# A change to a kernel

A Trainium2 kernel in raw Bass. Each change is traced through the code before it is run; then its result is given, and at the end why.

## The inputs

From the reference program:

~~~python
D_MODEL = 1024
BATCH = 1
SEQ = 512
DEPTH = 2
DEC_BATCH = 8
DEC_SEQ = 1
PAST_LEN = 2048
PAGE_SIZE = 128
MIX_HALF = D_MODEL // 2
SC_WIDTH = MIX_HALF
SC_K = 3
GLA_HEADS = 4
GLA_DV = MIX_HALF // GLA_HEADS
GLA_DK = GLA_DV // 2
GLA_RANK = 16
GLA_TAU = 16.0
GLA_CHUNK = 16
FOX_HEADS = 8
FOX_HD = MIX_HALF // FOX_HEADS
Q_BLOCK = 128
FOX_BIAS_LO = 3.0
FOX_BIAS_HI = 12.0
CF_WIDTH = MIX_HALF
CF_K = 31
D_FF = ((8 * D_MODEL + 3 * 256 - 1) // (3 * 256)) * 256
DN_ALPHA = (2 * DEPTH) ** 0.25
DN_BETA = (8 * DEPTH) ** -0.25
EPS = 1e-5
AB_SPLITS = (SC_WIDTH, SC_WIDTH, SC_WIDTH, GLA_HEADS * GLA_DK, GLA_HEADS * GLA_DK, GLA_HEADS * GLA_DV, GLA_HEADS * GLA_DV, GLA_RANK)
CD_SPLITS = (FOX_HEADS * FOX_HD, FOX_HEADS * FOX_HD, FOX_HEADS * FOX_HD, FOX_HEADS, CF_WIDTH, CF_WIDTH)
F32 = jnp.float32
kernel_name = 'hybrid_conv_gla_fox_conformer_step'
~~~

The reference program's inputs, by name, type and shape:

~~~text
x_prompt: float32 [1, 512, 1024]
x_sample: float32 [8, 1, 1024]
state_conv_a: float32 [8, 2, 512]
state_gla: float32 [8, 4, 64, 128]
cache_k: float32 [160, 128, 8, 64]
cache_v: float32 [160, 128, 8, 64]
cache_logf: float32 [160, 128, 8]
state_conv_d: float32 [8, 30, 512]
page_table: int32 [8, 16]
ab_w_in: float32 [1024, 3088]
ab_conv_w: float32 [3, 512]
gla_w_gate2: float32 [16, 256]
gla_b_gate: float32 [256]
gla_norm_g: float32 [128]
ab_w_out: float32 [1024, 1024]
cd_w_in: float32 [1024, 2568]
fox_b_f: float32 [8]
cf_conv_w: float32 [31, 512]
cf_conv_b: float32 [512]
cf_ln_g: float32 [512]
cf_ln_b: float32 [512]
cd_w_out: float32 [1024, 1024]
ffn_w_in: float32 [2, 1024, 5632]
ffn_w_out: float32 [2, 2816, 1024]
ln_g: float32 [2, 2, 1024]
ln_b: float32 [2, 2, 1024]
~~~

## The kernel

This version passes the check below. Parts that the changes do not touch are left out, as marked.

~~~python
from contextlib import ExitStack
import numpy as np
import concourse.bass as bass
from concourse import mybir
F32 = mybir.dt.float32
F32R = mybir.dt.float32r
BF16 = mybir.dt.bfloat16
I32 = mybir.dt.int32
ALU = mybir.AluOpType
ACT = mybir.ActivationFunctionType
AX = mybir.AxisListType.X
P = 128
D = 1024
KD = D // P
TP = 512
TS = 8
T = TP + TS
HT = T // 2
TX = T + 2
# ... lines 20 to 36 left out
RAW = 4
SPLIT = 2
# ... lines 39 to 55 left out
CONST_AT = {"ident": 0, "ones": 128, "later": 256, "scan": 384, "pick": 896, "causal": 904, "rows": 1032, "batch": 1040}
CONST_COLS = 904 + 128 + 8 + 4
IMASK_COLS = LEVELS * 64 + 128
def bass_hybrid_step(nc, A, O):
    with ExitStack() as ctx:
# ... lines 61 to 63 left out
        def sem(name):
            return ctx.enter_context(nc.semaphore(name))
# ... lines 66 to 71 left out
        SLOT = HALF_KF * P
        raw = at("raw", [P, RAW, SLOT], o_w)
        wh = at("wh", [P, SPLIT, SLOT], o_w + RAW * SLOT * 4, F32R)
        wl = at("wl", [P, SPLIT, SLOT], o_w + (RAW + SPLIT) * SLOT * 4, F32R)
# ... lines 76 to 98 left out
        q_wide = keep("q_wide", [P, 2, 4 * 34])
# ... lines 100 to 155 left out
        U_PAD = CF_TAPS - 1
        U_ROW = U_PAD + TP
        upad_flat = at("upad_flat", [P, 4 * U_ROW + TS], o_z + CD_A * TB)
        upad = upad_flat[:, 0:4 * U_ROW].rearrange("p (t n) -> p t n", t=4)
        o_k = o_z + TILES_CD * TB + 384
        assert (4 * U_ROW + TS) * 4 <= 4 * TB + 384
        pages = at("pages", [P, 4, 4, 512], o_k)
        o_d = o_k + 32768
        squares_d = at("squares_d", [P, 4, T], o_z + CD_A * TB)
        conv_hi = at("conv_hi", [P, 4, T], o_z + CD_A * TB, F32R)
        conv_lo = at("conv_lo", [P, 4, T], o_z + CD_GATE * TB, F32R)
        fox_hi = at("fox_hi", [P, 4, T], o_k, F32R)
        fox_lo = at("fox_lo", [P, 4, T], o_z + CD_Q * TB, F32R)
        lf_later = at("lf_later", [P, PAGES, 64], o_d)
        w_f = at("w_f", [P, 32 * KD + P], o_z + CD_K * TB)
        frow = [at(f"frow{i}", [P, T], o) for i, o in enumerate((o_gate_t, o_gate_t + TB, o_d + 8448, o_d + 8448 + TB,
                                                                 o_d + 8448 + 2 * TB))]
        left_rows = at("left_rows", [P, TP], o_gate_t, BF16)
        right_rows = [at("right_rows0", [P, TP], o_gate_t + TB, BF16), at("right_rows1", [P, TP], o_d + 8448 + TB, BF16)]
        first_part = at("first_part", [P, TP], o_gate_t + 2 * TP, BF16)
        second_part = at("second_part", [P, TP], o_gate_t + TB + 2 * TP, BF16)
        s_all = at("s_all", [P, NB, 8, PAGES + 1], o_d)
        decay = at("decay", [P, NB, 8, PAGES], o_d + 4352)
        prod_d = at("prod_d", [P, 4, TS, 31], o_d + 4352)
        p_blocks = at("p_blocks", [P, 2, PAGES, 32], o_lf_pages)
        o_rows = o_d + 8448 + 3 * TB
        assert o_rows + 2048 <= o_z + zone
        score_rows = at("score_rows", [P, 512], o_rows)
        vtok2 = at("vtok2", [P, GC, 512], o_xs)
        prob = at("prob", [P, 2, 2, 512], o_xs + 8192)
        prob_t = at("prob_t", [P, 2, 2, 512], o_xs + 16384)
        v_rows = at("v_rows", [P, 512], o_xs + 24576)
        conv_state = at("conv_state", [P, 4, TS, U_PAD], o_xs + 26624)
# ... lines 189 to 195 stand in the diff
        w_landed = [sem(f"w_landed{i}") for i in range(RAW)]
        w_rounded = sem("w_rounded")
        w_rest = sem("w_rest")
        slot_used = sem("slot_used")
        x_hi = sem("x_hi")
        x_split = sem("x_split")
        acc_free = [sem(f"acc_free{i}") for i in range(2)]
        dve_own = sem("dve_own")
        act_own = sem("act_own")
        setup = sem("setup")
        ln_first = sem("ln_first")
        ln_guess = sem("ln_guess")
        ln_part = sem("ln_part")
        ln_added = sem("ln_added")
        ln_middle = sem("ln_middle")
        ln_squared = sem("ln_squared")
        ln_sum = sem("ln_sum")
        ln_centered = sem("ln_centered")
        ln_sq = sem("ln_sq")
        ln_var = sem("ln_var")
        ln_veps = sem("ln_veps")
        ln_std = sem("ln_std")
        ln_scaled = sem("ln_scaled")
        ln_out = sem("ln_out")
        ln_sq_added = sem("ln_sq_added")
        gb_hi, gb_split = sem("gb_hi"), sem("gb_split")
        gate_scaled, up_scaled, wgb_ready = sem("gate_scaled"), sem("up_scaled"), sem("wgb_ready")
        cd_scaled, cd_done = sem("cd_scaled"), sem("cd_done")
        gate_ready = sem("gate_ready")
        half_done = sem("half_done")
        hid_ready = sem("hid_ready")
        hid_hi = sem("hid_hi")
        hid_split = sem("hid_split")
# ... lines 229 to 234 left out
        w_first_hi, w_first_lo, wr_rounded, wr_rest = (sem(n) for n in ("w_first_hi", "w_first_lo", "wr_rounded", "wr_rest"))
# ... lines 236 to 253 left out
        later_in = sem("later_in")
        page_in = [sem(f"page_in{i}") for i in range(4)]
        lf_in = sem("lf_in")
        pages_free = sem("pages_free")
        s_ready_all, m_diag, m_cast, s_shifted, p_all, l_part, l_sum, pv_all = (
            sem(n) for n in ("s_ready_all", "m_diag", "m_cast", "s_shifted", "p_all", "l_part", "l_sum", "pv_all"))
        u_ready, d_tap, d_sampled, y_cd = (sem(n) for n in ("u_ready", "d_tap", "d_sampled", "y_cd"))
        m_part, m_rows, r_ready, past_copied, l_copied = (
            sem(n) for n in ("m_part", "m_rows", "r_ready", "past_copied", "l_copied"))
        cv_mean, cv_centered, cv_sq, cv_var, cv_taken, cv_std, cv_scaled, cv_out = (
            sem(n) for n in ("cv_mean", "cv_centered", "cv_sq", "cv_var", "cv_taken", "cv_std", "cv_scaled", "cv_out"))
        block = ctx.enter_context(nc.Block())
        PH = {}
        s0 = t0 = 0
        for name, slots, tiles in (("ab_in", 24, 24), ("ab_out", 8, 16), ("f0_in", 44, 44), ("f0_out", 16, 8),
                                   ("cd_in", 20, 20), ("cd_out", 8, 16), ("f1_in", 44, 44), ("f1_out", 16, 8)):
            PH[name] = (s0, slots, t0, tiles)
            s0, t0 = s0 + slots, t0 + tiles
        SLOTS = s0
        BLOCKS = {"f0_out": HALF_KF, "f1_out": HALF_KF}
        def halves(ap):
            return ap.rearrange("p (h n) -> p h n", h=2)
        @block.sync
        def _(sp):
            def weights(name, i):
                for j in range(RAW):
                    weight_slot(name, i, j)
            def weight_slot(name, i, j, first=False):
                if not first:
                    sp.wait_ge(w_rest, PH[name][0] + 4 * i + j + 1 - RAW)
                src = A["w_" + name][bass.ds(4 * i + j, 1)].rearrange("o p n -> p (o n)")
                sp.dma_start(raw[:, j, 0:BLOCKS.get(name, KD) * P], src).then_inc(w_landed[j], 16)
            for h in range(2):
                sp.dma_start(raw[:, 0, 512 * h:512 * h + 512], A["w_ab_in"][0, :, 512 * h:512 * h + 512]).then_inc(w_first_in[h], 16)
# ... lines 288 to 294 stand in the diff
            weight_slot("ab_in", 0, 2, first=True)
            weight_slot("ab_in", 0, 3, first=True)
            sp.dma_start(con[:], A["consts"]).then_inc(con_in, 16)
            sp.dma_start(imask[:], A["imask"]).then_inc(state_in, 16)
            sp.dma_start(table[:], A["table"]).then_inc(state_in, 16)
            sp.dma_start(conv_a_state[:], A["conv_a_state"]).then_inc(state_in, 16)
            sp.dma_start(gla_s0[:], A["gla_state"]).then_inc(state_in, 16)
            with sp.Fori(1, 6) as i:
                weights("ab_in", i)
            with sp.Fori(0, 2) as i:
                weights("ab_out", i)
            sp.wait_ge(table_clamped, 1)
            with sp.Fori(0, NB) as i:
                weights("f0_in", i)
                for g in range(PAGES):
                    if g % 8 == 0:
                        ids = nc.values_load_multi_w_load_instructions(
                            table[0:1, bass.ds(i * PAGES + g, 8)], engines=(mybir.EngineType.SP,),
                            min_val=0, max_val=PHYS - 1, skip_runtime_bounds_check_because=CLAMPED)[1]
                    sp.dma_start(lf_pages[:, g, bass.ds(i, 1), :].rearrange("p o h -> p (o h)"),
                                 A["cache_logf"][bass.ds(ids[g % 8], 1)].rearrange("o p h -> p (o h)")).then_inc(lf_in, 16)
            with sp.Fori(NB, 11) as i:
                weights("f0_in", i)
            with sp.Fori(0, 4) as i:
                weights("f0_out", i)
            for i in range(2):
                weights("cd_in", i)
            sp.dma_start(w_f[:], A["w_f"]).then_inc(par_in, 16)
            def page_ids(n):
                return nc.values_load_multi_w_load_instructions(
                    table[0:1, bass.ds(n, PAGES)], engines=(mybir.EngineType.SP,), min_val=0, max_val=PHYS - 1,
                    skip_runtime_bounds_check_because=CLAMPED)[1]
            def page_slot(cache, ids, count):
                sp.wait_ge(pages_free, count + 1)
                s = used_slot[0] % 4
                used_slot[0] += 1
                for g in range(4):
                    sp.dma_start(pages[:, s, g, :], cache[bass.ds(ids[4 * s + g], 1)].rearrange("o p n -> p (o n)"))\
                      .then_inc(page_in[s], 16)
            used_slot = [0]
            def weights_and_keys(i, name, k):
                for j in range(4):
                    if j % 2 == 0:
                        ids = page_ids((i - 1) * 32 + 16 * (j // 2))
                    for h in range(2):
                        page_slot(A["cache_kt"], ids, (i - 1) * 8 + (2 * j + h))
                    if name == "cd_in" or j < SPLIT:
                        weight_slot(name, k, j)
            with sp.Fori(1, 4) as i:
                weights_and_keys(i, "cd_in", i + 1)
            weights_and_keys(4, "cd_out", 0)
            def values(b):
                ids = page_ids(b * PAGES)
                for s in range(4):
                    page_slot(A["cache_v"], ids, b * 4 + (32 + s))
            values(0)
            sp.wait_ge(slot_used, SPLIT + PH["cd_in"][0] + TILES_CD)
            sp.dma_start(conv_state[:], A["conv_d_state"]).then_inc(state_in, 16)
            with sp.Fori(1, NB) as b:
# ... lines 354 to 357 left out
            with sp.Fori(0, 11) as i:
                weights("f1_in", i)
            with sp.Fori(0, 4) as i:
                weights("f1_out", i)
            for first, behind in ((0, 2), (2, 4), (4, 6), (6, 7), (7, 8)):
                sp.wait_ge(ln_out, 3 * KD + behind)
                sp.dma_start(O["y"][:, first:behind, :], x[:, first:behind, :]).then_inc(y_sent, 16)
            sp.wait_ge(y_sent, 80)
            sp.wait_ge(out_sent, 16 * OUT_CD)
            sp.wait_ge(logf_sent, 16)
            sp.wait_ge(conv_sent, 16)
        @block.scalar
        def _(act):
# ... lines 371 to 375 left out
            def rounded(i4, n, j, b):
                act.wait_ge(w_landed[j], i4)
                act.wait_ge(slot_used, n + 1)
                nc.scalar.activation(wh[:, j % SPLIT, 0:b * P], raw[:, j, 0:b * P], ACT.Copy).then_inc(w_rounded, 1)
            def next_rounded(name, i, j, last):
# ... lines 381 to 387 left out
                rounded(group * 16 + 16, s + 4 * i + j + SPLIT, (j + SPLIT) % 4, b)
# ... lines 389 to 417 left out
            def split_rows(dst, src, k):
                nc.scalar.activation(dst[:, k, 0:T], src, ACT.Copy).then_inc(x_hi, 1)
            def scaled_and_rounded(name, idx, i, j):
                _, slots, t, tiles = PH[name]
# ... lines 422 to 425 left out
                if m == 0:
                    nc.scalar.activation(xh[:, :, T:TX], par[:, at:at + 16].rearrange("p (k c) -> p k c", c=2), ACT.Copy)\
                        .then_inc(gb_hi, 1)
                nc.scalar.activation(xh[:, m, 0:T], x[:, m, :], ACT.Copy, scale=par[:, at + 2 * m:at + 2 * m + 1])\
# ... lines 430 to 440 left out
            def halves_before_ln(name, idx, inside=None):
                s, _, t, _ = PH[name]
                at = PARAM_AT["ln_gb"] + 16 * LN_OF[idx]
                def of_tile(m):
                    act.wait_ge(acc_free[m % 2], (t + KD + m) // 2 + 2)
                    if m == 0:
                        if name == "ab_out":
                            act.wait_ge(out_sent, 16 * OUT_AB)
                        nc.scalar.activation(xh[:, :, T:TX], par[:, at:at + 16].rearrange("p (k c) -> p k c", c=2), ACT.Copy)\
                            .then_inc(gb_hi, 1)
                    nc.scalar.activation(xh[:, m, 0:T], x[:, m, :], ACT.Copy, scale=par[:, at + 2 * m:at + 2 * m + 1])\
# ... lines 452 to 495 left out
            def gated(name, idx):
# ... lines 497 to 502 left out
                def hidden(m, first=False):
                    act.wait_ge(hid_ready, m0 + m + 2)
                    nc.scalar.activation(hh[:, bass.ds(m, 1), :].rearrange("p o n -> p (o n)"), (up_0 if first else hid_t)[:], ACT.Copy)\
                        .then_inc(hid_hi, 1)
                def tile(i, j):
                    m = i * 2 + j // 2
                    if j % 2 == 0:
                        gate(m)
                    else:
                        hidden(m)
                def at_slot(i, j):
                    if i == 0 and j < 2:
                        squares(idx, j)
                    elif (i, j) == (0, 2):
                        deviation(idx)
                    elif (i, j) == (0, 3):
                        gate(0, first=True)
                        next_rounded(name, 1, 0, False)
                        hidden(0, first=True)
                        gate(1)
                    elif (i, j) == (1, 0):
                        hidden(1)
                        scaled_row(idx, 0)
                    elif (i, j) == (1, 1):
                        gate(2)
                        hidden(2)
                        scaled_row(idx, 1)
                    else:
                        tile(i, j)
                        m = 2 * i + j // 2
                        if j % 2 == 1 and m <= KD:
                            scaled_row(idx, m - 1)
                product(name, tile, head=(5, at_slot), ahead=(1, 0))
            act.wait_ge(slot_used, 1)
            act.wait_ge(setup, 1)
            nc.scalar.activation(own_c[:], eps_c[:], ACT.Copy)
            for k in range(KD):
                if k < 2:
# ... lines 541 to 550 stand in the diff
            act.wait_ge(con_in, 16)
            nc.scalar.activation(ident_b[:], ident, ACT.Copy)
            nc.scalar.activation(causal_b[:], con[:, 904:1032], ACT.Copy).then_inc(setup, 1)
            act.wait_ge(setup, 2)
            def level_exps(levels):
                for l in levels:
                    act.wait_ge(lv_diff, l + 1)
                    nc.scalar.activation(gdiff[:, l % 2], gdiff[:, l % 2], ACT.Exp, scale=1.0 / 16.0).then_inc(lv_exp, 1)
            def linear_attention(i):
                if i == 0:
                    act.wait_ge(z_sum, 1)
                    for t in range(2):
                        last = nc.scalar.activation(halves(zpre[:, t, :]), ps[:, 4 + 2 * t:6 + 2 * t, 0:HT], ACT.Identity,
                                                    bias=par[:, PARAM_AT["b_gate"] + t:PARAM_AT["b_gate"] + t + 1])
                    link(last)
                    link(nc.scalar.activation(zexp[:], zpre[:], ACT.Abs))
                    link(nc.scalar.activation(zexp[:], zexp[:], ACT.Exp, scale=-1.0))
                    nc.scalar.activation(zexp[:], zexp[:], ACT.Ln, bias=1.0).then_inc(z_log, 1)
                elif i == 1:
                    act.wait_ge(v_turned, 1)
                    for c in range(GC):
                        last = nc.scalar.activation(vtok[:, c, :], ps[:, 4 + c, :], ACT.Copy)
                    last.then_inc(v_tok, 1)
                    act.wait_ge(log_a, 1)
                    nc.scalar.activation(tiny[:].rearrange("p (a b) -> p a b", a=2), loga[:, :, TP:T], ACT.Exp,
                                         scale=1.0 / 16.0).then_inc(sam_decay, 1)
                    level_exps((0, 1))
                elif i == 2:
                    act.wait_ge(vsam_turned, 1)
                    nc.scalar.activation(vsam[:], ps[0:NB, 7, :], ACT.Copy).then_inc(vsam_copied, 1)
                elif i == 5:
                    for j in range(2):
                        act.wait_ge(acc_free[j], TILES_AB // 2 + 1)
                    nc.scalar.activation(pj[:, AB_G:AB_G + 4, :], pj[:, AB_G:AB_G + 4, :], ACT.Silu).then_inc(g_silu, 1)
            def exps_inside(i, j):
# ... lines 586 to 590 left out
                if (i, j) == (5, 0):
# ... lines 592 to 595 left out
                    nc.scalar.activation(sam_copy[:], ps[:, 6, :], ACT.Copy).then_inc(sam_rows, 1)
                elif (i, j) == (5, 1):
                    act.wait_ge(sam_o, 1)
                    act.wait_ge(kw_exp, 1)
                    for part in range(2):
                        last = nc.scalar.activation(
                            gla_o[:, :, TP + 4 * part:TP + 4 * part + 4].rearrange("p (a c) g -> p a g c", c=2),
                            ps[:, 7, 256 * part:256 * part + 256].rearrange("p (a g c) -> p a g c", a=2, g=4)[:, :, :, 0:2], ACT.Copy)
# ... lines 604 to 609 left out
            product("ab_in", inside=exps_inside, behind=linear_attention)
            act.wait_ge(kw_turned, 1)
            for c in range(GC):
                last = nc.scalar.activation(kwtok[:, c, :], ps[:, 6 + c // 2, 256 * (c % 2):256 * (c % 2) + 256], ACT.Copy)
            last.then_inc(kw_tok, 1)
            def outputs_of(two):
                act.wait_ge(o_sum, two + 1)
                for c in (2 * two, 2 * two + 1):
                    at_ = 256 * (c % 2)
                    last = nc.scalar.activation(gla_o[:, :, P * c:P * c + P].rearrange("p (a c) t -> p c a t", c=2),
                                                ps[:, 4 + 2 * two:6 + 2 * two, at_:at_ + 256].rearrange("p c (a t) -> p c a t", a=2), ACT.Copy)
# ... lines 621 to 649 left out
            def forget_parts(h):
                act.wait_ge(f_sum, 2 * h + 1)
                nc.scalar.activation(frow[1][:, HT * h:HT * h + HT], ps[:, 4, 0:HT], ACT.Copy).then_inc(f_read, 1)
# ... lines 653 to 666 left out
            def score_rows_of(part):
                act.wait_ge(pages_free, 16 * part + 20)
                act.wait_ge(kt_done, part)
                nc.scalar.activation(score_rows[:], ps[:, 5 + 2 * part, :], ACT.Copy).then_inc(ks_copied, 1)
# ... lines 671 to 682 left out
            def probabilities(n):
                w, b = P * (UNIT_TILES[n % 4] + 1), n % 2
                act.wait_ge(r_ready, n + 1)
                for h2 in range(2):
                    last = nc.scalar.activation(prob[:, b, h2, 0:w], prob[:, b, h2, 0:w], ACT.Copy,
# ... lines 688 to 721 left out
            def value_tokens(c):
                act.wait_ge(v_turned, c + 2)
                nc.scalar.activation(vtok2[:, c, :], ps[:, (2, 3, 4, 2)[c], :], ACT.Copy).then_inc(v_tok, 1)
            def turned_copy(n):
# ... lines 726 to 729 left out
                nc.scalar.activation(prob_t[:, n % 2, :, 0:w], ps[:, 2:4, 0:w], ACT.Copy).then_inc(pt_copied, 1)
# ... lines 731 to 748 left out
            def evacuate(pair):
                act.wait_ge(pv_done, 4 * pair + 4)
                nc.scalar.activation(pj2[:, CD_Q + pair, 0:TP], ps[:, 4, :], ACT.Copy).then_inc(o_evac, 1)
# ... lines 752 to 782 left out
        def _(pool):
            def rest(n, j, b):
                pool.wait_ge(w_rounded, n + 1)
                nc.gpsimd.tensor_tensor(wl[:, j % SPLIT, 0:b * P], raw[:, j, 0:b * P],
                                        wh[:, j % SPLIT, 0:b * P].bitcast(F32), ALU.subtract).then_inc(w_rest, 1)
# ... lines 788 to 795 left out
            def product(name, tile=None, peeled=1, behind=None):
                n = PH[name][1] // 4
                start = 0
                if behind:
                    for i in range(n):
                        for j in range(4):
                            if name == "ab_in" or i == 0:
# ... lines 803 to 805 left out
                if name == "cd_out":
                    pool.wait_ge(w_rest, PH["cd_out"][0] + SPLIT)
# ... lines 808 to 822 left out
                            if tile and peeled == 1:
                                tile(i, j)
                for i in range(n - peeled, n):
                    for j in range(4):
                        next_rest(name, i, j, i == n - 1)
                        if tile:
                            tile(i, j)
            def hidden(name):
                m0 = 0 if name == "f0_in" else 22
                def tile(i, j):
                    if j % 2 == 1:
                        m = i * 2 + j // 2
                        pool.wait_ge(hid_hi, m0 + m + 1)
                        src = up_0 if isinstance(i, int) and (i, j) == (0, 1) else hid_t
                        nc.gpsimd.tensor_tensor(hl[:, bass.ds(m, 1), :].rearrange("p o n -> p (o n)"), src[:],
                                                hh[:, bass.ds(m, 1), :].rearrange("p o n -> p (o n)").bitcast(F32),
                                                ALU.subtract).then_inc(hid_split, 1)
                return tile
            def squares_added(name, idx):
                base = LN_BASE[idx]
                def after_tile(m):
                    for i in CENTERED_AT.get(m, ()):
                        if 1 <= i < KD - 1:
                            pool.wait_ge(ln_sq, base + i + 1)
                            if i > 1:
                                pool.wait_ge(ln_added, i - 1)
                            nc.gpsimd.tensor_tensor(gate_t[:], gate_t[:], hid_t[:], ALU.add).then_inc(ln_added, 1)
                product(name, lambda i, j: after_tile(2 * i + j // 2) if j % 2 == 1 else None, peeled=2)
            nc.gpsimd.memset(eps_c[:], EPS).then_inc(setup, 1)
            pool.sem_inc(hid_split, 1)
            for h in range(2):
                pool.wait_ge(w_first_hi, h + 1)
                nc.gpsimd.tensor_tensor(wl[:, 0, 512 * h:512 * h + 512], raw[:, 0, 512 * h:512 * h + 512],
                                        wh[:, 0, 512 * h:512 * h + 512].bitcast(F32), ALU.subtract).then_inc(w_first_lo, 1)
            pool.wait_ge(w_first_lo, 2)
            pool.sem_inc(w_rest, 1)
            pool.sem_inc(w_rounded, 1)
            rest(1, 1, KD)
            def zero_attn(i):
                if i == 1:
                    pool.wait_ge(log_a, 1)
                    nc.gpsimd.memset(attn[:], 0.0).then_inc(attn_zero, 1)
            product("ab_in", behind=zero_attn)
            pool.wait_ge(conv_a_ready, 1)
            pool.dma_start(O["conv_a_p"], pj[:, AB_CG:AB_CG + 4, TP - 2:TP]).then_inc(out_sent, 16)
            pool.dma_start(O["conv_a_s"], conv_a_state[:]).then_inc(out_sent, 16)
            pool.wait_ge(sam_state, 1)
            pool.dma_start(O["gla_s"], gla_s0[:]).then_inc(out_sent, 16)
            for j in range(4):
                next_rest("ab_out", 0, j, False)
                if j == 2:
                    pool.wait_ge(state_c, GC)
                    pool.dma_start(O["gla_p"], gla_s[:, GC - 1]).then_inc(out_sent, 16)
            for j in range(4):
                next_rest("ab_out", 1, j, True)
            product("f0_in", hidden("f0_in"))
            product("f0_out")
            def outputs_beside(i):
                if i == 3:
                    pool.wait_ge(u_ready, 4)
                    pool.dma_start(O["conv_d_p"], upad[:, :, TP:TP + CF_TAPS - 1]).then_inc(conv_sent, 16)
                    pool.wait_ge(f_done, 1)
                    pool.dma_start(O["logf"], frow[2][0:8, :]).then_inc(logf_sent, 16)
            product("cd_in", behind=outputs_beside)
            wd = par_of("conv_d", 4 * CF_TAPS).rearrange("p (t j) -> p t j", j=CF_TAPS)
            U = CD_GATE
            pool.wait_ge(state_in, 80)
            pool.wait_ge(s_ready_all, 2)
            nc.gpsimd.tensor_tensor(prod_d[:, :, :, 0:U_PAD], conv_state[:], wd[:, :, None, 0:U_PAD].to_broadcast([P, 4, TS, U_PAD]),
                                    ALU.mult).then_inc(d_sampled, 1)
            nc.gpsimd.tensor_tensor(prod_d[:, :, :, U_PAD], u_sample[:], wd[:, :, U_PAD:].to_broadcast([P, 4, TS]), ALU.mult)\
                .then_inc(d_sampled, 1)
            n, step = CF_TAPS, 2
            while n > 1:
                half = n // 2
                pool.wait_ge(d_sampled, step)
                nc.gpsimd.tensor_tensor(prod_d[:, :, :, 0:half], prod_d[:, :, :, 0:half], prod_d[:, :, :, n - half:n], ALU.add)\
                    .then_inc(d_sampled, 1)
                n, step = n - half, step + 1
            pool.wait_ge(d_sampled, step)
            nc.gpsimd.tensor_tensor(pj2[:, U:U + 4, TP:T], prod_d[:, :, :, 0], par_of("cf_b", 4)[:, :, None].to_broadcast([P, 4, TS]),
                                    ALU.add).then_inc(d_sampled, 1)
            pool.wait_ge(d_sampled, D_SAMPLE_STEPS)
            nc.gpsimd.tensor_copy(conv_state_out[:, :, :, 0:U_PAD - 1], conv_state[:, :, :, 1:U_PAD]).then_inc(d_sampled, 1)
            nc.gpsimd.tensor_copy(conv_state_out[:, :, :, U_PAD - 1], u_sample[:]).then_inc(d_sampled, 1)
            pool.wait_ge(pages_free, 4 + 64)
            pool.dma_start(O["kt"], pj2[:, CD_K:CD_K + 4, :]).then_inc(out_sent, 16)
            pool.dma_start(O["vt"], pj2[:, CD_V:CD_V + 4, :]).then_inc(out_sent, 16)
            pool.wait_ge(d_sampled, D_SAMPLE_STEPS + 2)
            pool.dma_start(O["conv_d_s"], conv_state_out[:]).then_inc(out_sent, 16)
            pool.wait_ge(logf_sent, 16)
            product("cd_out")
            pool.wait_ge(out_sent, 16 * OUT_CD)
            product("f1_in", hidden("f1_in"))
            squares_added("f1_out", 4)
        @block.tensor
# ... lines 919 to 932 stand in the diff
                return mm
            def product(name, split=None, idx=None, ln=None, rows=x_rows, order=range(KD), behind_tile=None, behind_body=None,
                        behind_slot=None, inside=None):
                s, slots, t, _ = PH[name]
                hi, lo = rows
                end = T if ln is None else TX
                def body(i, first_slots=False, behind=None):
# ... lines 940 to 947 stand in the diff
                            par2, tile, first, lastk = j // 2, t // 2 + i, j % 2 == 0, j % 2 == 1
                            if first:
                                pe.wait_ge(acc_free[par2], tile + 1)
                            pe.wait_ge(hid_split, (0 if name == "f0_out" else KF) + (HALF_KF if first else KF) + 1)
                            out = [ps[:, 2 * par2 + h, 0:HT] for h in range(2)]
                            for k in range(HALF_KF):
                                kk = k + (0 if first else HALF_KF)
                                mm = three(out, j % 2, kk, k, *hid_rows, first and k == 0, lastk and k == HALF_KF - 1)
                            mm.then_inc(slot_used, 1)
                        else:
                            pe.wait_ge(acc_free[j % 2], t // 2 + i * 2 + j // 2 + 1)
                            out = [ps[:, 2 * (j % 2) + h, 0:end - HT if h else HT] for h in range(2)]
                            for nth, k in enumerate(order):
                                if first_weights and k == 4:
                                    pe.wait_ge(w_first_lo, 2)
                                if first_slots and j == 0:
# ... lines 964 to 970 stand in the diff
                                    square_sums(ln)
                            if first_slots and j == 0 and ln is not None:
                                mean_sums(ln)
                            if first_slots and j == 1 and behind_slot:
                                behind_slot()
                            if behind:
                                behind(j)
                start = 0
                if split is not None:
                    body(0, True)
                    start = 1
                if behind_body:
                    behind_body(0)
                    for i in range(1, slots // 4):
                        body(i, behind=lambda j, i=i: inside(i, j))
                        behind_body(i)
                    return
                if behind_tile:
                    for i in range(1, slots // 4):
                        body(i, behind=lambda j, i=i: behind_tile(i, j))
                    return
                if idx is not None:
                    half = slots // 8
                    if start < half:
                        with pe.Fori(start, half) as i:
                            body(i)
                    pe.wait_ge(ln_first, 1)
                    for h in range(2):
                        mm = nc.tensor.matmul(ps[:, 4 + h, 0:HT], ones, rstd[:, HT * h:HT * h + HT], start=True, stop=True)
                    mm.then_inc(ln_guess, 1)
                    start = half
                with pe.Fori(start, slots // 4) as i:
                    body(i)
            def product_halves(name, split, rows, first, behind=None):
                s, _, t, _ = PH[name]
                hi, lo = rows
                for half in range(2):
                    for j in range(4):
                        pe.wait_ge(w_rest, s + 4 * half + j + 1)
                        for t2 in range(2):
# ... lines 1011 to 1013 left out
                            for k in range(4):
                                if j == 0 and t2 == 0:
                                    pe.wait_ge(x_split, split + 4 * half + k + 1)
                                mm = three(out, j % 2, 4 * (first ^ half) + k, 4 * t2 + k, hi, lo, k == 0, k == 3)
# ... lines 1018 to 1049 left out
            def level_scores(l):
# ... lines 1051 to 1054 left out
                for u in range(GC * 4):
                    h2, hp, c = u % 2, u // 2 % 2, u // 4
                    r0, place = 64 * h2, 2 * c + hp
                    rows = qk[l % 2][r0:r0 + 64, hp, P * c:P * c + P]
                    bank = 4 + 2 * (l % 2) + h2
                    out = ps[:, bank, 64 * place:64 * place + 64].rearrange("p (n b) -> p n b", b=half)
                    mm = nc.tensor.matmul(out, rows, rows.rearrange("p (n b) -> p n b", b=2 * half)[:, :, half:],
# ... lines 1062 to 1142 left out
            def gate_rows():
                pe.wait_ge(wr_rest, 1)
                for k in range(KD):
                    for w, rows, a, z in ((wr_hi, xh, True, False), (wr_hi, xl, False, False), (wr_lo, xh, False, True)):
                        for h in range(2):
                            mm = nc.tensor.matmul(ps[:, 4 + h, 0:HT], w[:, 16 * k:16 * k + P], rows[:, k, HT * h:HT * h + HT],
                                                  start=k == 0 and a, stop=k == KD - 1 and z)
                mm.then_inc(r_sum, 1)
            product("ab_in", split=0, behind_slot=gate_rows, behind_body=linear_attention, inside=attention_inside)
# ... lines 1152 to 1265 left out
            def key_slots(i, j):
# ... lines 1267 to 1279 left out
                for s in range(4) if b == 0 else (2 * (j % 2), 2 * (j % 2) + 1):
                    pe.wait_ge(page_in[s], 64 * b + 64)
                    for pair in range(4):
                        for g in range(4):
                            mm = nc.tensor.matmul(ps[32 * g:32 * g + 32, 5 + 2 * (b // 4), P * s:P * s + P],
                                                  q_wide[:, two, 32 * pair:32 * pair + 32], pages[:, s, g, P * pair:P * pair + P],
# ... lines 1286 to 1439 left out
        def _(dve):
# ... lines 1441 to 1446 left out
            for free in (acc_free[0], acc_free[1], hid_ready):
                dve.sem_inc(free, 1)
# ... lines 1449 to 1494 left out
            def residual(name, idx):
                s, slots, t, tiles = PH[name]
                at = PARAM_AT["ln_gb"] + 16 * LN_OF[idx]
                hi = {0: 2, 1: 3, 3: 5}[idx] * KD
                for m in range(tiles):
# ... lines 1500 to 1502 left out
                    if 0 < m < KD - 1:
                        dve.wait_ge(acc_free[m % 2], (t + m) // 2 + 2)
                        link(V.tensor_tensor(rstd[:], x[:, 0, :] if m == 1 else rstd[:], x[:, m, :], ALU.add))
                        if m == KD - 2:
                            dve.sem_inc(ln_part, 1)
# ... lines 1508 to 1511 left out
                    dve.wait_ge(x_hi, hi + m + 1)
                    V.scalar_tensor_tensor(out=xl[:, m, 0:T], in0=x[:, m, :], scalar=par[:, at + 2 * m:at + 2 * m + 1],
                                           in1=xh[:, m, 0:T].bitcast(F32), op0=ALU.mult, op1=ALU.subtract).then_inc(x_split, 1)
            def of_half(name, half, m):
                s, _, t, _ = PH[name]
# ... lines 1517 to 1525 left out
            def second_halves(name, idx):
                s, _, t, _ = PH[name]
                at = PARAM_AT["ln_gb"] + 16 * LN_OF[idx]
                hi = {0: 2, 1: 3, 3: 5}[idx] * KD
                for m in range(KD):
# ... lines 1531 to 1533 left out
                    if 0 < m < KD - 1:
                        dve.wait_ge(acc_free[m % 2], (t + KD + m) // 2 + 2)
                        link(V.tensor_tensor(rstd[:], x[:, 0, :] if m == 1 else rstd[:], x[:, m, :], ALU.add))
                        if m == KD - 2:
                            dve.sem_inc(ln_part, 1)
# ... lines 1539 to 1542 left out
                    dve.wait_ge(x_hi, hi + m + 1)
# ... lines 1544 to 1561 left out
            def mean_taken(dst, j, at, copied, count):
# ... lines 1563 to 1566 left out
                dve.wait_ge(acc_free[j], count)
# ... lines 1568 to 1589 left out
            def rest_rows(src, lo):
                for k in range(KD):
                    dve.wait_ge(x_hi, lo + k + 1)
# ... lines 1593 to 1595 left out
            def hidden(name, idx):
                s, _, t, _ = PH[name]
# ... lines 1598 to 1611 left out
                    dve.wait_ge(gate_ready, m + (m0 + 1))
                    V.scalar_tensor_tensor(out=up[:], in0=up[:], scalar=wgb[:, at, 1:2], in1=gate[:], op0=ALU.add, op1=ALU.mult)\
                        .then_inc(hid_ready, 1)
                def pair(m, row=None, taken=False):
                    if not taken:
                        gate_taken(m, gate_t, 0)
                    gate_of_rows(m, gate_t)
                    if row is not None:
                        scale_row(idx, row)
                    dve.wait_ge(hid_split, m + (m0 + 1))
                    up_taken(m, hid_t, 1)
                    up_of_rows(m, hid_t)
                    product_of(m, hid_t, gate_t, 1)
                mean_of_rows(idx)
                center(idx, range(0, 4))
                gate_taken(0, gate_0, 2)
                center(idx, range(4, KD))
                up_taken(0, up_0, 3)
                add_squares(idx)
                gate_taken(1, gate_t, 0)
                inverse_deviation(idx)
                gate_of_rows(0, gate_0)
                up_of_rows(0, up_0)
                dve.wait_ge(hid_split, m0 + 1)
                up_taken(1, hid_t, 1)
                product_of(0, up_0, gate_0, 3)
                gate_of_rows(1, gate_t)
                up_of_rows(1, hid_t)
                product_of(1, hid_t, gate_t, 1)
                gate_taken(2, gate_t, 0)
                scale_row(idx, 0)
                pair(2, 1, taken=True)
                for m in range(3, KD + 1):
# ... lines 1645 to 1651 stand in the diff
            dve.wait_ge(wr_rounded, 1)
            a = PARAM_AT["w_r"]
            V.tensor_tensor(wr_lo[:], par[:, a:a + 240], wr_hi[:].bitcast(F32), ALU.subtract).then_inc(wr_rest, 1)
            copy_tiles("ab_in", pj, 0, 2)
            dve.wait_ge(r_sum, 1)
            V.tensor_copy(halves(r_t[:]), ps[0:16, 4:6, 0:HT]).then_inc(r_copied, 1)
            copy_tiles("ab_in", pj, 2, 4)
            dve.wait_ge(par_in, 16)
            dve.wait_ge(con_in, 16)
            dve.wait_ge(z_log, 1)
            link(V.scalar_tensor_tensor(out=loga[:], in0=zpre[:], scalar=0.0, in1=zexp[:], op0=ALU.min, op1=ALU.subtract))
            dve.sem_inc(log_a, 1)
            for t in range(2):
                last = V.tensor_tensor_scan(gcum[:, t, :], scan_on, loga[:, t, 0:TP], 0.0, ALU.mult, ALU.add)
            link(last)
            copy_tiles("ab_in", pj, 4, 8)
            dve.wait_ge(acc_free[0], 4 + 1)
            dve.wait_ge(acc_free[1], 4 + 1)
            link(V.tensor_scalar(pj[:, AB_Q:AB_Q + 2, :], pj[:, AB_Q:AB_Q + 2, :], 64 ** -0.5, None, ALU.mult))
            dve.wait_ge(state_in, 64)
            V.tensor_scalar(table[:], table[:], 0, PHYS - 1, ALU.max, ALU.min).then_inc(table_clamped, 1)
            def level_diff(l):
                half = P >> (l + 1)
                g = gcum[:].rearrange("p t (n b) -> p (t n) b", b=2 * half)
                d = gdiff[:, l % 2].rearrange("p t (n b) -> p (t n) b", b=2 * half)
                mid = g[:, :, half - 1:half].to_broadcast([P, 2 * TP // (2 * half), half])
                V.tensor_tensor(d[:, :, half:], g[:, :, half:], mid, ALU.subtract)
                V.tensor_tensor(d[:, :, 0:half], mid, g[:, :, 0:half], ALU.subtract).then_inc(lv_diff, 1)
            def level_qk(l):
                half = P >> (l + 1)
                def by_block(ap):
                    return ap.rearrange("p t (n b) -> p t n b", b=2 * half)
                d, o = by_block(gdiff[:, l % 2]), by_block(qk[l % 2][:])
# ... lines 1685 to 1707 left out
            copy_tile("ab_in", pj, 8, 0)
# ... lines 1709 to 1767 left out
            for i in range(2, 6):
                for j in range(4):
                    if 4 * i + j > 8:
                        copy_tile("ab_in", pj, 4 * i + j, j)
# ... lines 1772 to 1840 left out
            def normed(two):
                dve.wait_ge(root_cast, two + 1)
                rows = gla_o[:, :, tokens(two)]
                V.scalar_tensor_tensor(out=rows, in0=rows, scalar=par_of("norm_g", 1),
# ... lines 1845 to 1909 left out
            dve.sem_inc(later_in, 1)
# ... lines 1911 to 1920 left out
            def stage_query(b):
                dve.wait_ge(pages_free, b * 4)
                wide = q_wide[:, b % 2, :].rearrange("p (a c) -> p a c", c=34)
# ... lines 1924 to 1931 left out
            def forget_gates(part):
# ... lines 1933 to 1937 left out
                elif part == 1:
# ... lines 1939 to 1942 left out
                    dve.sem_inc(f_done, 1)
# ... lines 1944 to 1969 left out
            def gated_tile(t):
# ... lines 1971 to 1981 left out
                dve.sem_inc(u_ready, 1)
            def taps(count, tiles):
                for _ in range(count):
# ... lines 1985 to 2006 left out
            def shift(part, bank):
                dve.wait_ge(m_cast, part + 1)
                rows = sa[:, 32 * part:32 * part + 32]
                V.tensor_tensor(rows, rows, ps[:, bank, 256:288][:, :, None].to_broadcast([P, 32, PAGES + 1]), ALU.subtract)\
# ... lines 2011 to 2019 left out
            def weight_rest(m):
                n, slot = PH["cd_in"][0] + m + SPLIT, (m + SPLIT) % 4
                if m == 4:
                    dve.wait_ge(w_rest, n)
                dve.wait_ge(w_rounded, n + 1)
                V.tensor_tensor(wl[:, slot % SPLIT, 0:KD * P], raw[:, slot, 0:KD * P], wh[:, slot % SPLIT, 0:KD * P].bitcast(F32),
                                ALU.subtract).then_inc(w_rest, 1)
# ... lines 2027 to 2173 left out
NEXT = {"ab_in": "ab_out", "ab_out": "f0_in", "f0_in": "f0_out", "f0_out": "cd_in", "cd_in": "cd_out",
# ... lines 2175 to 2222 left out
def kernel(x_prompt, x_sample, state_conv_a, state_gla, cache_k, cache_v, cache_logf, state_conv_d, page_table,
# ... lines 2224 to 2233 left out
    arrays["xt"] = _chunks(tokens.T)
# ... lines 2235 to 2247 left out
    def put(name, a, rows=slice(0, P)):
        a = np.asarray(a)
        a = a.reshape(a.shape[0], -1)
        par[rows, PARAM_AT[name]:PARAM_AT[name] + a.shape[1]] = a
# ... lines 2252 to 2274 left out
    A, O, feed = {}, {}, {}
    for name, a in arrays.items():
        a = np.ascontiguousarray(a)
        feed[f"in_{name}"] = a
        A[name] = nc.dram_tensor(f"in_{name}", a.shape, _mybir.dt.from_np(a.dtype), kind="ExternalInput").ap()
    for name, shape in _OUTS.items():
        O[name] = nc.dram_tensor(f"out_{name}", shape, F32, kind="ExternalOutput").ap()
    bass_hybrid_step(nc, A, O)
    res = _run(nc, [feed], core_ids=[0]).results[0]
    o = {n: np.asarray(res[f"out_{n}"]) for n in _OUTS}
    def rows(a):
        return np.ascontiguousarray(a.transpose(2, 1, 0)).reshape(a.shape[2], -1)
    y, kt, vt, lf = rows(o["y"]), rows(o["kt"]), rows(o["vt"]), o["logf"].T
# ... lines 2288 to 2298 left out
~~~

## The check

Each version is built for the chip and then run in the instruction-level simulator with its race detector on. The run must end, and the outputs must be finite and agree with the reference within bounds. A version can fail by a data race, a semaphore race, a deadlock, NaN or inf, wrong values, a read of memory that it has not written, or a refusal by the build. The simulator fills memory that was never written with NaN and refuses most reads of bytes that still belong to an earlier tile. The race detector takes semaphore waits and drains, with what follows from them, as order. Queue order serves between TensorE's matmuls and transposes, except in the row-tile case below; on another engine it does not order a compute instruction's write after an earlier compute instruction's read, whatever the distance. It also counts as data races, when nothing orders them, two engines on one PSUM bank and 32-partition quadrant, reads included; two matmuls from different row tiles of one tiling mode into one bank and quadrant; and two Pool instructions in which different Q7 cores both read or both write the same 16 partitions, the cores being counted from each operand's start partition. A wait on an engine's compute instruction covers its earlier compute instructions. Most reads of SBUF or PSUM bytes last written under another tensor's name are refused, padding included.

## Change 1, to the kernel above

~~~diff
--- before.py
+++ after.py
@@ -189,7 +189,8 @@
         conv_state_out = at("conv_state_out", [P, 4, TS, U_PAD], o_d + 4352)
         assert 26624 + 3840 <= 2 * KD * TX * 4
         ps = ctx.enter_context(nc.psum_tensor("ps", [P, 8, 512], F32))
-        x_in = [sem(f"x_in{i}") for i in range(4)]
+        x_in = [sem(f"x_in{i}") for i in range(5)]
+        warm = sem("warm")
         par_in = sem("par_in")
         con_in = sem("con_in")
         state_in = sem("state_in")
@@ -288,7 +289,7 @@
                 sp.dma_start(x[:, h:h + 1, :], A["xt"][:, h:h + 1, :]).then_inc(x_in[h], 16)
             sp.dma_start(x[:, 2:4, :], A["xt"][:, 2:4, :]).then_inc(x_in[2], 16)
             sp.dma_start(x[:, 4:6, :], A["xt"][:, 4:6, :]).then_inc(x_in[3], 16)
-            sp.dma_start(x[:, 6:8, :], A["xt"][:, 6:8, :]).then_inc(x_in[3], 16)
+            sp.dma_start(x[:, 6:8, :], A["xt"][:, 6:8, :]).then_inc(x_in[4], 16)
             weight_slot("ab_in", 0, 1, first=True)
             sp.dma_start(par[:], A["params"]).then_inc(par_in, 16)
             sp.sem_inc(w_landed[0], 16)
@@ -541,10 +542,9 @@
                     act.wait_ge(w_first_in[k], 16)
                     nc.scalar.activation(wh[:, 0, 512 * k:512 * k + 512], raw[:, 0, 512 * k:512 * k + 512], ACT.Copy)\
                         .then_inc(w_first_hi, 1)
-                act.wait_ge(x_in[min(k, 2 + k // 4)], 16 if k < 4 else 32)
+                act.wait_ge(x_in[k if k < 2 else 1 + k // 2], 16)
                 split_rows(xh, x[:, k, :], k)
-                if k == 4:
-                    rounded(16, 1, 1, KD)
+            rounded(16, 1, 1, KD)
             act.wait_ge(par_in, 16)
             a = PARAM_AT["w_r"]
             nc.scalar.activation(wr_hi[:], par[:, a:a + 240], ACT.Copy).then_inc(wr_rounded, 1)
@@ -919,14 +919,20 @@
         def _(pe):
             pe.sem_inc(slot_used, SPLIT)
             pe.sem_inc(pages_free, 4)
+            def idle_products(count):
+                for _ in range(count):
+                    nc.tensor.matmul(ps[:, 7, 0:264], q_wide[:, 0, 0:P], q_wide[:].rearrange("p a n -> p (a n)")[:, 0:264], start=True, stop=True)
+            pe.wait_ge(warm, 1)
+            idle_products(5)
             def rows_of(t):
                 return [t[:, k, :] for k in range(t.shape[1])]
             x_rows = (rows_of(xh), rows_of(xl))
             hid_rows = (rows_of(hh), rows_of(hl))
             ab_rows = (rows_of(mh_ab), rows_of(ml_ab))
             cd_rows = (rows_of(fox_hi) + rows_of(conv_hi), rows_of(fox_lo) + rows_of(conv_lo))
-            def three(out, slot, k, block_at, hi, lo, start, stop, end=T):
-                for w, rows, a, z in ((wh, hi, True, False), (wh, lo, False, False), (wl, hi, False, True)):
+            def three(out, slot, k, block_at, hi, lo, start, stop, end=T, terms=(0, 1, 2)):
+                for term in terms:
+                    w, rows, a, z = ((wh, hi, True, False), (wh, lo, False, False), (wl, hi, False, True))[term]
                     for h in range(2):
                         mm = nc.tensor.matmul(out[h], w[:, slot, block_at * P:block_at * P + P],
                                               rows[k][:, HT * h:end if h else HT], start=start and a, stop=stop and z)
@@ -940,8 +946,11 @@
                     for j in range(4):
                         n = s + i * 4 + j
                         first_weights = name == "ab_in" and first_slots and j == 0
+                        rests_last = name == "ab_in" and first_slots and j == 1
                         if first_weights:
                             pe.wait_ge(w_first_lo, 1)
+                        elif rests_last:
+                            pe.wait_ge(w_rounded, n + 1)
                         else:
                             pe.wait_ge(w_rest, n + 1)
                         if name in BLOCKS:
@@ -964,7 +973,13 @@
                                     if ln is not None and k == 0:
                                         pe.wait_ge(gb_split, LN_OF[ln] + 1)
                                     pe.wait_ge(x_split, split + nth + 1)
-                                mm = three(out, j % 2, k, k, hi, lo, nth == 0, nth == KD - 1, end)
+                                mm = three(out, j % 2, k, k, hi, lo, nth == 0, nth == KD - 1, end, (0, 1) if rests_last else (0, 1, 2))
+                                if first_weights and k == 0:
+                                    idle_products(2)
+                                if rests_last and nth == KD - 1:
+                                    pe.wait_ge(w_rest, n + 1)
+                                    for r in range(KD):
+                                        mm = three(out, j % 2, r, r, hi, lo, False, r == KD - 1, end, (2,))
                                 if nth == KD - 1:
                                     mm.then_inc(slot_used, 1)
                                 if first_slots and j == 3 and k == 3 and ln is not None:
@@ -1645,7 +1660,7 @@
                     pair(m, m - 1)
                 with dve.Fori(KD + 1, 22) as m:
                     pair(m)
-            V.memset(q_wide[:], 0.0)
+            V.memset(q_wide[:], 0.0).then_inc(warm, 1)
             link(V.memset(qblk[:], 0.0))
             link(V.memset(small_b[:], 0.0))
             rest_rows(x_rows, 0)
~~~

### Trace

1. Hunks in order.
 - `x_in` grows from 4 to 5 semaphores, and `warm` is new.
 - The DMA of `x[:, 6:8, :]` moves from `x_in[3]` to `x_in[4]`.
 - ACT's x loop waits 16 on `x_in[k if k < 2 else 1 + k // 2]`. `rounded(16, 1, 1, KD)` moves from k == 4 to after the loop (`wh` slot 1, `w_rounded`).
 - PE waits `warm` 1 and runs 5 matmuls of `q_wide` by `q_wide` into bank 7. `three` gains `terms`.
 - For ab_in, i = 0, j = 1, PE waits `w_rounded` n+1 in place of `w_rest` n+1.
 - In that slot the `wl` terms go last, behind `w_rest`. Two idle matmuls follow k = 0 of j = 0.
 - DVE's `memset` of `q_wide` increments `warm`.

2. Does each x wait name its DMA? k = 0 gives 0, 1 gives 1, 2 and 3 give 2, 4 and 5 give 3, 6 and 7 give 4. Each of these semaphores has one printed DMA of 16, and index 4 is the fifth entry. The wait of 16 is the whole count, as the Trainium skill's DMA page requires ("only the full 16 means all data landed").

3. Can the moved `rounded` block? It waits `w_landed[1]` 16 and `slot_used` 2. `pe.sem_inc(slot_used, SPLIT)` gives 2 before PE waits on `warm`, so PE's new wait holds nothing back here. The x loop itself waits only on DMAs. `w_landed[1]` comes from a DMA issued with `first=True`, which skips the `w_rest` wait.

4. Does `warm` arrive? The printed DVE code before `V.memset(q_wide[:], 0.0)` consists of `sem_inc`s and definitions; lines 1441-1446 are left out. The memset covers all 2·136 = 272 columns, and the idle matmul reads columns 0..127 and 0..263, so every byte is written first under the name `q_wide`. The later `stage_query` writes come after DVE has waited for PE results such as `r_sum`, issued behind the idle matmuls, so write-after-read is ordered.

5. Is the idle matmul legal and clear of bank 7's users? Both operands are F32 in SBUF, 128 stationary columns and 264 moving; 264 fp32 is 1056 bytes of a 2 KiB bank. The key products already feed `q_wide` to `nc.tensor.matmul`. Product banks for ab_in are `2 * (j % 2) + h`, thus 0..3, and `gate_rows` uses 4 and 5. Readers of bank 7 on ACT follow waits on later PE work (`z_sum`, `v_turned`). The pair inside j = 0 lands while banks 0 and 1 have open groups, but a `start` clears bits only in its own bank, 7.

6. Is the j = 1 sum right? Terms 0 and 1 for k = 0..7: `start` is true only at nth 0 with `a`, that is, on the first `wh`·`hi` product per bank. Then term 2 runs for r = 0..7 with start False, and stop at r = 7. That is 24 products per half, as before. `mm.then_inc(slot_used, 1)` sits after the inner loop, so it attaches to the last `wl` product. The x rows were all awaited through `x_split` in j = 0. ACT's slot 3 rounding needs `slot_used` 4, hence comes after the deferred reads of slot 1.

7. Does `wl` slot 1 have its producer ahead? `rest(1, 1, KD)` on Pool waits `w_rounded` 2, writes `wl[:, 1]`, and raises `w_rest` from 1 to 2. PE waits `w_rest` 2 before term 2. No cycle: that Pool write depends on ACT only.

8. What meets PE's new `pe.wait_ge(w_rounded, n + 1)` with n = 1, a value of 2? Two engines increment `w_rounded`:
 - Pool: `pool.sem_inc(w_rounded, 1)`, after `pool.wait_ge(w_first_lo, 2)`; call it P.
 - ACT: slot 1 through the moved `rounded` (A1), then slot 2 through `next_rounded` (A2).
The intended pair is P and A1.

9. Can A2 come before P? A2 waits `w_landed[2]`, from a DMA issued with no Pool dependence, and `slot_used` 3. That third count comes from PE's last matmul of j = 0. PE waited `w_first_lo` 2 there, but P is a separate instruction behind Pool's own wait on that value. So the `w_first_lo` increment precedes both P and A2, and nothing printed orders P against A2. ACT's `setup` waits reach back only to Pool's early `memset`. If Pool stalls between its wait and `sem_inc(w_rounded, 1)`, A1 and A2 bring the value to 2 without P. Lines 389-417 of ACT's product are left out; no printed line supplies the edge.

10. Was the semaphore ambiguous before? Its earlier waiter for value 2 is Pool in `rest(1, 1, KD)`. There P precedes the wait in Pool's own program, so the second count could only be A1. PE formerly waited `w_rest`, whose two first increments are both Pool's. PE has no such program order with P. The pattern elsewhere is guarded: `weight_rest` on DVE has `dve.wait_ge(w_rest, n)` before its first increment, and Pool waits `w_rest` again before cd_out, so mixed incrementers are handed over with a wait.

11. Does the ambiguity harm data? In both pairs A1 is present, since ACT issues A1 before A2 and an increment marks completion. So `wh` slot 1 is rounded when PE reads it, and values are right on every schedule. `wh` slot 0, which A2 overwrites, was already consumed by j = 0. Therefore the fault would not be a data race or wrong values: it is a wait that {P, A1} or {A1, A2} can meet.

12. Two more semaphores: the core has 256, of which some are reserved, but the total is partly left out and cannot be formed.

13. Weighing: the idle matmuls, x semaphores and deferred `wl` terms close. The remaining place is PE's `w_rounded` 2, with increments from Pool and ACT whose order the printed lines do not fix. The check names that as a semaphore race. It depends on the detector treating P and A2 as alternatives although the data stays safe, so a pass remains quite possible. The forecast is a semaphore race at PE's second slot of ab_in.

Verdict before the run: it fails with a semaphore race (chance of passing: 44 in 100).

### Result

The version failed with a semaphore race.

~~~text
SemaphoreRace: Activation (I-1601) increments semaphore 113:w_rounded from 2 to 3 and is not ordered after PE (I-3282)'s wait for it >= 2, which can be met by Pool (I-2809) (incremented it to 1) and also by this update: on hardware the wait may pass after either.
~~~

## Trying a fix

Step 9 found it: Activation I-1601 (2 to 3) is A2, Pool I-2809 (to 1) is P, PE I-3282 is the wait for 2. The repair can order P before A2; P ahead of Pool's `w_first_lo` products does this through PE's slot 0, keeping the early wait.

~~~diff
--- before.py
+++ after.py
@@ -851,4 +851,5 @@
             nc.gpsimd.memset(eps_c[:], EPS).then_inc(setup, 1)
             pool.sem_inc(hid_split, 1)
+            pool.sem_inc(w_rounded, 1)
             for h in range(2):
                 pool.wait_ge(w_first_hi, h + 1)
@@ -857,5 +858,4 @@
             pool.wait_ge(w_first_lo, 2)
             pool.sem_inc(w_rest, 1)
-            pool.sem_inc(w_rounded, 1)
             rest(1, 1, KD)
             def zero_attn(i):
~~~

P now precedes the Pool products whose `w_first_lo` count of 2 PE awaits in slot 0. A2 waits for `slot_used` 3 from that slot, so it follows P, and it follows A1 on ACT. The totals of `w_rounded` stay the same, and no printed wait uses its first count. The remaining risks are a left-out waiter and a second fault, perhaps in the idle products, that the first one hid. Chance of passing: 86 in 100.

The patched version passed the check.

The pass confirms that placing `pool.sem_inc(w_rounded, 1)` ahead of the `w_first_lo` products cures the ambiguity; the patched version was not run on a chip. The order is real and no wait is added, so the overlap that the change sought stays. That no left-out line waits for the first count of `w_rounded` is not shown line by line, and the printed code shows no other place to mend.

## Why change 1 failed

A semaphore wait counts increments and not their source. An increment outside the counted set is safe when ordered after the wait, or after the increments that the wait counted. The check's race detector applies this rule. Before the change PE waited on `w_rest`, whose first two increments are both Pool's.

The wait can pass after either pair, but neither harms the data, so only the checker objects: each pair includes slot 1's rounding, since the Trainium skill's PSUM page calls the ScalarE queue strict FIFO, with updates on completion. No chip run was made.

The trace in hindsight. The forecast was right, and by the real cause. Steps 8 and 9 decided it, and they hold.

Step 9 rested on lines 389-417 being left out; the result settles that no hidden edge supplied the missing order. Step 13's doubt, whether the detector counts an ambiguity that harms no data, is settled: it does. The idle products, the `x_in` split and the deferred `wl` terms remain in the patched version, so the check accepts them there, and step 12's semaphore count did not stop it either.

To carry over. When a wait moves to a semaphore that several engines or DMAs increment, list every increment that could make up the awaited value, and require each one outside the intended set to be ordered after the wait or after the increments that it counts, those already ordered before the wait (as P is before Pool's own wait) apart, even if the data would be safe.
